# A change to a kernel

A Trainium2 kernel in raw Bass. Each change is traced through the code before it is run; then its result is given, and at the end why.

## The inputs

From the reference program:

~~~python
D_MODEL = 2048
BATCH = 1
SEQ = 1024
DEPTH = 1
DEC_BATCH = 8
DEC_SEQ = 4
PAST_LEN = 8192
PAGE_SIZE = 128
ML_H = 4
ML_W = D_MODEL // 2
ML_DH = ML_W // ML_H
SA_H = 4
SA_W = D_MODEL // 4
SA_DH = SA_W // SA_H
MEM_H = 4
MEM_W = D_MODEL // 4
MEM_DH = MEM_W // MEM_H
MIX_W = ML_W + SA_W + MEM_W
IDX_H = 8
IDX_D = 64
IDX_SCALE = (IDX_H * IDX_D) ** -0.5
TOPK_MAX = 256
N_MEM = 256
CHUNK = 64
Q_BLOCK = 128
ROPE_THETA = 10000.0
EPS = 1e-6
F32 = jnp.float32
IN_SPLITS = (
    ('ml_q', ML_W), ('ml_k', ML_W), ('ml_v', ML_W), ('ml_o', ML_W), ('ml_z', ML_W),
    ('ml_i', ML_H), ('ml_f', ML_H),
    ('sa_q', SA_W), ('sa_k', SA_W), ('sa_v', SA_W), ('sa_z', SA_W),
    ('idx_q', IDX_H * IDX_D), ('idx_k', IDX_D), ('idx_w', IDX_H),
    ('mem_q', MEM_W), ('mem_z', MEM_W),
)
IN_W = sum(w for _, w in IN_SPLITS)
kernel_name = 'hymba_mlstm_dsa_memory_decode_step'
_drawn_inputs = setup_inputs
def setup_inputs(seed: int = 0) -> dict:
    key = jax.random.key(seed)
    ks = jax.random.split(key, 24)
    n_pages = PAST_LEN // PAGE_SIZE
    n_used = DEC_BATCH * n_pages
    n_pool = n_used + (n_used + 3) // 4
    def nrm(k, shape, s=1.0):
        return s * jax.random.normal(k, shape, F32)
    page_table = jax.random.permutation(ks[10], n_pool)[:n_used].reshape(DEC_BATCH, n_pages).astype(jnp.int32)
    b_gates = jnp.concatenate([nrm(ks[14], (DEPTH, ML_H), 0.1), 3.0 + nrm(ks[15], (DEPTH, ML_H), 0.5)], axis=-1)
    return {
        'x_prompt': nrm(ks[0], (BATCH, SEQ, D_MODEL)),
        'x_sample': nrm(ks[1], (DEC_BATCH, DEC_SEQ, D_MODEL)),
        'state_mlstm_C': nrm(ks[2], (DEPTH, DEC_BATCH, ML_H, ML_DH, ML_DH), 0.05),
        'state_mlstm_n': nrm(ks[3], (DEPTH, DEC_BATCH, ML_H, ML_DH), 0.5),
        'state_mlstm_m': nrm(ks[4], (DEPTH, DEC_BATCH, ML_H)),
        'cache_k': nrm(ks[5], (DEPTH, n_pool, PAGE_SIZE, SA_H, SA_DH)),
        'cache_v': nrm(ks[6], (DEPTH, n_pool, PAGE_SIZE, SA_H, SA_DH)),
        'cache_kidx': nrm(ks[7], (DEPTH, n_pool, PAGE_SIZE, IDX_D)),
        'cache_mem_k': nrm(ks[8], (DEPTH, DEC_BATCH, N_MEM, MEM_H, MEM_DH)),
        'cache_mem_v': nrm(ks[9], (DEPTH, DEC_BATCH, N_MEM, MEM_H, MEM_DH)),
        'page_table': page_table,
        'mem_prompt': nrm(ks[11], (BATCH, N_MEM, D_MODEL)),
        'g_pre': 1.0 + nrm(ks[12], (DEPTH, D_MODEL), 0.05),
        'w_in': nrm(ks[13], (DEPTH, D_MODEL, IN_W), D_MODEL ** -0.5),
        'b_gates': b_gates,
        'g_head': 1.0 + nrm(ks[16], (DEPTH, ML_W), 0.05),
        'w_mem_k': nrm(ks[17], (DEPTH, D_MODEL, MEM_W), D_MODEL ** -0.5),
        'w_mem_v': nrm(ks[18], (DEPTH, D_MODEL, MEM_W), D_MODEL ** -0.5),
        'g_mem': 1.0 + nrm(ks[19], (DEPTH, D_MODEL), 0.05),
        'w_out': nrm(ks[20], (DEPTH, MIX_W, D_MODEL), MIX_W ** -0.5),
        'g_post': 1.0 + nrm(ks[21], (DEPTH, D_MODEL), 0.05),
    }
def setup_inputs(seed=0):
    import zlib
    import numpy as np
    out = dict(_drawn_inputs(seed))
    spreads = {}
    factors = {}
    for name, (base, spread) in spreads.items():
        noise = np.random.default_rng([zlib.crc32(name.encode()), seed]).standard_normal(out[name].shape)
        drawn = base * np.exp(spread * noise) if base else spread * noise
        out[name] = jnp.asarray(drawn.astype(out[name].dtype))
    for name, factor in factors.items():
        out[name] = (out[name] * factor).astype(out[name].dtype)
    return out
~~~

## The kernel

This version passes the check below. Parts that the changes do not touch are left out, as marked.

~~~python
import math
from contextlib import ExitStack
import numpy as np
import concourse.bass as bass
from concourse import mybir
F32 = mybir.dt.float32
I32 = mybir.dt.int32
U32 = mybir.dt.uint32
BF16 = mybir.dt.bfloat16
ALU = mybir.AluOpType
ACT = mybir.ActivationFunctionType
AX = mybir.AxisListType.X
P = 128
D = 2048
KT = D // P
SEQ = 1024
# ... lines 17 to 19 left out
QT = SEQ // P
# ... lines 21 to 26 left out
IDX_H, IDX_D = 8, 64
# ... lines 28 to 33 left out
C_Q, C_K, C_V, C_O, C_Z = (ML_W * j for j in range(5))
# ... lines 35 to 43 left out
T_Q, T_K, T_MQ, T_IQ, T_IK, T_SLOTS = 0, 4, 8, 12, 16, 17
NEG = -3.0e38
# ... lines 46 to 69 left out
class Program:
# ... lines 71 to 80 left out
    def run(self, stage):
        with ExitStack() as self.stage:
            self.in_stage = []
            stage(self)
            with self.nc.Block() as block:
                @block.sync
                def _(sp):
                    for s in self.in_stage:
                        sp.sem_clear(s)
    def sems(self, name, n):
        return [self.sem(f"{name}{j}") for j in range(n)]
    def sb(self, name, shape, dt=F32, at=None):
        return (at or self.outer).enter_context(self.nc.sbuf_tensor(name, shape, dt))
    def ps(self, name, shape, at, dt=F32):
        return at.enter_context(self.nc.psum_tensor(name, shape, dt))
    def scratch(self, name, shape, dt=F32):
        return self.nc.dram_tensor(name, shape, dt, kind="Internal").ap()
# ... lines 98 to 110 left out
class Gates:
    def __init__(self, k, st, wide):
        S = k.sem
# ... lines 114 to 119 left out
    def load(self, sp):
        k, ins, g_in = self.k, self.k.ins, self.loaded
        gi, gf, _, _, _, _, rst, isf = self.tables
        bg, m0, *_ = self.small
        for c, dst in ((C_I, gi), (C_F, gf)):
# ... lines 125 to 129 left out
    def store(self, sp):
        k, outs = self.k, self.k.outs
        gi, gf, lf, bb, mm, t1, _, _ = self.tables
# ... lines 133 to 140 left out
    def scalar(self, act, step):
        nc, g_abs, g_act = self.k.nc, self.steps, self.acted
        gi, _, lf, _, mm, t1, _, _ = self.tables
# ... lines 144 to 181 left out
        for (x, cs, n), (y, _, _) in zip(chunks(mm), chunks(bb)):
# ... lines 183 to 193 left out
        for (x, cs, n), (y, _, _), (z, _, _), (w, _, _) in zip(chunks(lf), chunks(bb), chunks(gi), chunks(gf)):
# ... lines 195 to 201 left out
class FirstProjection:
    MEM_K, MEM_V = -1, -2
    BLOCKS = [[(C_IQ, 288), (C_I, 8)], [(MEM_K, HW)], [(C_IQ + 288, 296)], [(MEM_V, HW)]]
# ... lines 205 to 217 left out
        at = 0
        for c0, n in self.BLOCKS[b]:
# ... lines 220 to 223 left out
    def quarter(self, w, j):
# ... lines 225 to 246 left out
def project_index(k):
    nc, ins, outs = k.nc, k.ins, k.outs
    S = k.sem
# ... lines 250 to 263 left out
    with ExitStack() as st:
        bank = [k.ps(f"bank{j}", [P, 512], st) for j in range(P_BANKS)]
# ... lines 266 to 269 left out
        area = k.area
# ... lines 271 to 289 left out
        at = 7 * TOK
# ... lines 291 to 322 left out
        def _(sp):
# ... lines 324 to 329 left out
            def load_first(part):
                s, dst = weights_of_piece(0, part)
                for c0, lo, hi in fp.pieces_of(0, 0, fp.WIDTH[0]):
                    sp.dma_start(dst[:, :, lo:hi], k.w_in_v[:, s, c0:c0 + hi - lo]).then_inc(w_first[part], 16)
            def load_w(b, part):
                c0, wd = fp.BLOCKS[b][0]
                s, dst = weights_of_piece(b, part)
# ... lines 337 to 342 left out
            def store(m):
# ... lines 344 to 346 left out
                c0 = fp.BLOCKS[b][0][0]
# ... lines 348 to 352 left out
                if t == QT:
                    for j in range(4):
                        lo, hi = fp.quarter(wd, j)
# ... lines 356 to 364 left out
            def load_r(n):
# ... lines 366 to 370 left out
                for dst, src in ((ix[0:r, u, :, :].rearrange("p h d -> p (h d)"), k.proj[rs, C_IQ:C_IW]),
                                 (cs2[0:r, u, :, :], ins["rot64"][rs, :, :])):
                    sp.dma_start(dst, src).then_inc(r_loaded[u], 16)
# ... lines 374 to 426 left out
        def _(pool):
# ... lines 428 to 435 left out
            for n in range(N_TILES):
                r0, r = fp.rows(n)
                who, dst = ("prompt", slice(r0, r0 + r)) if n < QT else ("sample", slice(0, NS))
                pool.wait_ge(ix_done, n + 1)
                nc.gpsimd.dma_start(outs[f"{who}_kidx"][dst, :], rix[0:r, IDX_H, :]).then_inc(kidx_stored, 16)
# ... lines 441 to 447 left out
        def _(dve):
# ... lines 449 to 483 left out
        def _(act):
# ... lines 485 to 497 left out
            def evacuate(m):
# ... lines 499 to 501 left out
                if fp.TILES[m][1] < QT:
                    nc.scalar.activation(pout[:, j, 0:wd], src[:, 0:wd], ACT.Copy).then_inc(copied, 1)
                else:
# ... lines 505 to 507 left out
                    nc.scalar.activation(pout[:, j, 0:last], src[:, 0:last], ACT.Copy).then_inc(copied, 1)
            def keep_group(n, g):
# ... lines 510 to 514 left out
                nc.scalar.activation(keep_at[0:m, s:s + wd, 0:r],
                                     rbank[g][0:m, 0:wd * P].rearrange("p (h q) -> p h q", q=P)[:, :, 0:r],
                                     ACT.Copy).then_inc(g_kept, 1)
# ... lines 518 to 521 left out
                act.dma_start(k.headT[:, T_IQ:T_IK, at_], keep_at[:, 0:4, 0:r]).then_inc(r_stored, 16)
                act.dma_start(k.headT[0:IDX_D, T_IK, at_], keep_at[0:IDX_D, 4, 0:r]).then_inc(r_stored, 16)
# ... lines 524 to 545 left out
        def _(pe):
# ... lines 547 to 568 left out
            def multiply(m, extra):
                b, t = fp.TILES[m]
                wd, dst, prior = width(m), bank_of(m), bank_before(m)
# ... lines 572 to 578 left out
                for c in range(KT):
# ... lines 580 to 587 left out
                    elif t == QT:
                        for j in range(4):
                            lo, hi = fp.quarter(wd, j)
# ... lines 591 to 613 left out
class Quads:
# ... lines 615 to 622 left out
        self.PLACES = [dict(zip(("X", "21", "12", "22"), (ring[(i - n) % 4] for i in range(4))), **{"11": 1})
                       for n in range(self.N)]
    def column(self, n):
        return self.ORDER[n][0]
    def function(self, n):
# ... lines 628 to 630 left out
    def shaped(self, n):
        return self.function(n) != ACT.Copy
    def shaped_before(self, n):
        return sum(self.shaped(i) for i in range(n))
    def uses(self, n, name):
        j = self.PLACES[n][name]
        return sum(self.PLACES[i][x] == j for i in range(n + 1) for x in ("11", "21", "12", "22"))
LIMITS_IN, MERGE_IN, START_IN, IDS_IN, ROTARY_IN, DOTS_IN = 4, 5, 7, 8, 9, 12
def select(k):
    nc, ins, outs = k.nc, k.ins, k.outs
    S = k.sem
    fq = Quads()
    const, small, pick_in = S("select_consts"), S("select_small"), S("pick_loaded")
    pages = k.pages
# ... lines 645 to 651 stand in the diff
    (causal_out,) = k.queue_sems("causal_stored", 1)
    counted, bias_set, limits_set, search_sem = k.sems("span_counted", 2), k.sems("search_bias_set", 2), S("limits_set"), S("search_order")
    cand_ready, starts_ready, list_ready, gc_ready = (
# ... lines 655 to 658 left out
    q_loaded, product, decoded = k.sems("quarter_loaded", 5), S("product_ready"), S("quad_decode_ready")
    first_read, sums_read, decode_read = S("first_products_read"), S("sums_read"), S("quad_decode_copied")
    w_sums, x_sums, shaped = S("weight_sums"), S("row_sums"), S("quad_shaped")
    quad_out, decode_out = k.sems("quad_stored", 4), S("quad_decode_stored")
    r_loaded, mq_in, sa_done, sa_ord = k.sems("rot_loaded", 2), S("dec_mq_loaded"), S("sa_rotated"), S("sa_rotary_order")
# ... lines 664 to 668 left out
    UNITS = 32
# ... lines 670 to 680 left out
    with ExitStack() as st:
        bank = [k.ps(f"sbank{j}", [P, 512], st) for j in range(8)]
        rbank = bank[5:7]
        pout = k.sb("pout_b", [P, 6, 512], at=st)
# ... lines 685 to 690 left out
        relu = flat[:, 0:2048].rearrange("p (m n) -> p m n", n=512)
# ... lines 692 to 695 left out
        kiT = pout[:, 4:6, :].rearrange("p a n -> p (a n)")
        qiT = spare[:, :].rearrange("p (u j n) -> p u j n", u=2, n=P)
        causal = spare[:, :].rearrange("p (t n) -> p t n", t=2)
# ... lines 699 to 703 left out
        iw = k.sb("iw", [P, 6, IDX_H], at=st)
        pick = k.sb("pick_sb", [P, 2, 8], at=st)
        nbias = k.sb("nbias", [P, DEC_T], at=st)
        kpos = k.sb("kpos_sb", [P, 512], at=st)
        qrel = k.sb("qrel_sb", [P, 2 * QT], at=st)
# ... lines 709 to 732 left out
        parts = (slice(0, 3), slice(3, 6))
# ... lines 734 to 738 left out
        cut = k.sb("cut", [P, 6], at=st)
        signs = [spare[:, 512 * j:512 * (j + 1)].bitcast(BF16) for j in range(2)]
        scratch, prefix = ss[:, 1024:2048], spare
# ... lines 742 to 747 stand in the diff
        rqk = f2[:, 0:1024].rearrange("p (h d) -> p h d", d=DH)
        ta = f2[:, 1024:2048].rearrange("p (a h d) -> p a h d", a=2, d=DH // 2)
        cs = spare[:, 512:768].rearrange("p (u a d) -> p u a d", u=2, a=2)
# ... lines 751 to 753 left out
        def items():
            for j in range(2):
                yield j, 2 + j, j, 0, (3 + j) * P
# ... lines 757 to 762 stand in the diff
            return range(3 * (n - ROTARY_IN), 3 * (n - ROTARY_IN) + 3) if 0 <= n - ROTARY_IN < 3 else ()
        def turned_before(n, phase):
            if phase in (3, 5) and rotated_in(n):
                return [rotated_in(n)[(phase - 3) // 2]]
            if phase == 1 and rotated_in(n - 1):
# ... lines 768 to 770 left out
        def _(sp):
            sp.dma_start(pick[:, :, :], ins["pick"].rearrange("p (s c) -> p s c", s=2)).then_inc(pick_in, 16)
            for s2 in range(2):
                half = slice(64 * s2, 64 * s2 + 64)
                for par in range(2):
                    sp.dma_start(qi4[half, par, :, :], k.headT[64 * par:64 * par + 64, T_IQ:T_IK, SEQ:TOK]
                                 ).then_inc(const, 16)
            sp.dma_start(ktn[0:64, :], k.headT[0:IDX_D, T_IK, SEQ:TOK]).then_inc(const, 16)
            for s2 in range(2):
                sp.dma_start(kiT[64 * s2:64 * s2 + 64, :], k.headT[0:IDX_D, T_IK, 0:SEQ]).then_inc(ki_in, 16)
            for name, dst in (("new_bias", nbias), ("qrel", qrel), ("slot0", slot0), ("cand_base", cbase)):
                sp.dma_start(dst[:], ins[name][:, :]).then_inc(small, 16)
            sp.dma_start(kpos[:], ins["kpos"][0:1, :].partition_broadcast(P)).then_inc(small, 16)
            sp.dma_start(new0[:], ins["new_ids"][0:1, 0:2 * NS].partition_broadcast(P)).then_inc(small, 16)
            sp.dma_start(iw[:, :, :], k.proj[2 * P:SEQ, C_IW:C_MQ].rearrange("(i p) h -> p i h", p=P)
                         ).then_inc(small, 16)
            for tile, u in ((2, 0), (3, 1)):
                sp.dma_start(qiT[:, u, :, :], k.headT[:, T_IQ:T_IK, tile * P:(tile + 1) * P]).then_inc(q_in[u], 16)
            def load_quarter(n, name):
                j = fq.PLACES[n][name]
                c, h = int(name[0]) - 1, int(name[1]) - 1
                c0 = fq.column(n) + 256 * h
                sp.dma_start(quarter[j], k.w_in_v[:, 8 * c:8 * c + 8, c0:c0 + 256]).then_inc(q_loaded[j], 16)
            load_quarter(0, "11")
            load_quarter(0, "21")
# ... lines 796 to 801 stand in the diff
                             ).then_inc(q_in[tile % 2], 16)
            def load_next(n, name):
                j = fq.PLACES[n][name]
                if n + 1 < NQ:
                    for x in ("11", "21", "12", "22"):
                        if fq.PLACES[n + 1][x] == j:
                            load_quarter(n + 1, x)
            def store_quad(n, kind, t):
                lower, right = kind in (1, 2), kind >= 2
                if kind == 0:
                    sp.wait_ge(first_read, 8 * n + 4 + t + 1)
                elif fq.shaped(n):
                    sp.wait_ge(shaped, 12 * fq.shaped_before(n) + 4 * (kind - 1) + t + 1)
                else:
                    sp.wait_ge(sums_read, 20 * n + 4 * (kind + 1) + t + 1)
                if fq.turned(n):
                    r0, j = 256 * (t % 2) + (SEQ // 2 if lower else 0), t // 2 + (2 if right else 0)
                    if fq.column(n) == C_MQ:
                        dst = k.headT[:, T_MQ + j, r0:r0 + 256]
                    else:
                        c0 = fq.column(n) - C_Q + P * j
                        dst = k.qT[c0:c0 + P, r0:r0 + 256]
                else:
                    r0, c0 = t * P + (SEQ // 2 if lower else 0), fq.column(n) + (256 if right else 0)
                    dst = k.proj[r0:r0 + P, c0:c0 + 256]
                sp.dma_start(dst, qout[:, t, :]).then_inc(quad_out[t], 16)
            def store_quad_decode(n):
                sp.wait_ge(decode_read, n + 1)
                c0 = fq.column(n)
# ... lines 831 to 833 left out
            def stored_by(n):
                for t in range(4):
                    sp.wait_ge(quad_out[t], 64 * n)
                sp.wait_ge(decode_out, 64 * n)
            def load_r(n):
# ... lines 839 to 842 left out
                for dst, src in ((qk[0:r, u, :, :].rearrange("p h d -> p (h d)"), k.proj[rs, C_SQ:C_SV]),
                                 (cs[0:r, u, :, :], ins["rot128"][rs, :, :])):
                    sp.dma_start(dst, src).then_inc(r_loaded[u], 16)
# ... lines 846 to 851 left out
            def quad(n):
# ... lines 853 to 857 left out
                sp.wait_ge(w_sums, 4 * n + 4)
                sp.wait_ge(product, 28 * n + 12)
# ... lines 860 to 865 left out
                sp.wait_ge(product, 28 * n + 16)
# ... lines 867 to 874 left out
                sp.wait_ge(product, 28 * n + 20)
# ... lines 876 to 879 left out
                sp.wait_ge(product, 28 * n + 24)
                load_next(n, "12")
                if n + 1 == NQ:
                    sp.wait_ge(r_stored, 16 * N_TILES)
                    sp.dma_start(k.kT, k.headT[:, T_K:T_K + H, 0:SEQ]).then_inc(k.keys_in, 16)
# ... lines 885 to 888 left out
                if n + 1 == NQ:
                    sp.wait_ge(product, 28 * n + 28)
# ... lines 891 to 915 left out
        def _(pool):
            pool.wait_ge(const, 16 * 5)
            for p in range(1, 4):
                if p >= 2:
                    pool.wait_ge(pages_turned, p - 1)
# ... lines 921 to 925 left out
                order(nc.gpsimd.memset(bits[:, j:j + 1], 1 << j))
            order(nc.gpsimd.memset(flip[:], -2147483648))
# ... lines 928 to 933 stand in the diff
            def settle(g, r):
                cs_ = parts[g]
                pool.wait_ge(counted[g], 3 * (r + 1))
                order.step(nc.gpsimd.tensor_tensor(over[:, cs_], count[:, cs_], least[:, cs_], ALU.subtract))
                if r == 0:
                    order.step(nc.gpsimd.tensor_scalar(level[:, cs_], over[:, cs_], 0.0, -2147483648.0, ALU.is_gt, ALU.mult))
                    order.step(nc.gpsimd.tensor_scalar(side[:, cs_], over[:, cs_], 0.0, 2.0, ALU.is_gt, ALU.mult))
                    order.step(nc.gpsimd.tensor_scalar(side[:, cs_], side[:, cs_], -1.0, None, ALU.add))
                else:
                    order.step(nc.gpsimd.tensor_tensor(over[:, cs_], over[:, cs_], side[:, cs_], ALU.mult))
                    order.step(nc.gpsimd.tensor_scalar(kept[:, cs_], over[:, cs_], 0.0, float(1 << (31 - r)), ALU.is_gt,
# ... lines 945 to 955 left out
            pool.wait_ge(causal_out, 16 * 2)
# ... lines 957 to 972 left out
            for n in range(N_TILES):
                r0, r = rows(n)
                who, dst = ("prompt", slice(r0, r0 + r)) if n < QT else ("sample", slice(0, NS))
# ... lines 976 to 996 left out
        def _(pe):
            def turn(n):
# ... lines 999 to 1001 left out
                if n:
                    pe.wait_ge(kt_a, n)
                for c in range(8):
                    if c == 4 and n:
                        pe.wait_ge(kt_v, n)
# ... lines 1007 to 1011 left out
                if n % 8 == 7:
                    pe.wait_ge(unit_turned, 2 * n + 2)
                    pe.sem_inc(pages_turned, 1)
            def dot(n):
                p = n // 8
                pe.wait_ge(kt_a, n + 1)
                pe.wait_ge(kt_v, n + 1)
# ... lines 1019 to 1022 left out
                for b2 in range(2):
                    half = slice(64 * b2, 64 * b2 + 64)
# ... lines 1025 to 1027 left out
            def total(n):
# ... lines 1029 to 1032 left out
                for h in range(2):
                    half = slice(64 * h, 64 * h + 64)
                    last = nc.tensor.matmul(bank[j][half, :], wz[:, 2 * p + h, half], relu[:, (n + h) % 4, :],
                                            start=p == 0, stop=p == 3)
                last.then_inc(summed, 1)
# ... lines 1038 to 1050 left out
            last.then_inc(dotted, 1)
            pe.wait_ge(relu_s, UNITS + 1)
            for p in range(4):
# ... lines 1054 to 1071 stand in the diff
            pe.wait_ge(relus, 84)
            at = None
            def quad_decode(n):
                for c in range(KT):
                    for j in range(4):
                        name = f"{1 + c // 8}{1 + j // 2}"
                        last = nc.tensor.matmul(bank[4][NS * j:NS * (j + 1), 0:P], k.xT[:, c, SEQ:TOK],
                                                at[name][:, c % 8, P * (j % 2):P * (j % 2 + 1)], start=c == 0,
                                                stop=c == KT - 1, skip_group_check=True)
                last.then_inc(decoded, 1)
# ... lines 1082 to 1094 left out
            def quad(n):
                nonlocal at
                at = {name: quarter[j] for name, j in fq.PLACES[n].items()}
                loaded = lambda name: pe.wait_ge(q_loaded[fq.PLACES[n][name]], 16 * fq.uses(n, name))
                upper, lower = 0, SEQ // 2
                of_x = lambda c0, r0: lambda c, a, b: k.xT[:, c0 + c, r0 + a:r0 + b]
                of = lambda x: lambda c, a, b: x[:, c, a:b]
                for phase, (x, name, first_) in enumerate((
                        (of_x(0, upper), "11", True), (of_x(8, upper), "21", False), (of(rows_b), "11", True),
                        (of_x(0, lower), "X", True), (of_x(8, lower), "21", False), (of(rows_a), "12", True),
# ... lines 1105 to 1110 stand in the diff
                        if phase == 0:
                            if opening:
                                loaded("11")
                            if n:
                                last_of = t | 1 if fq.turned(n - 1) else t
                                pe.wait_ge(sums_read, 20 * (n - 1) + 16 + last_of + 1)
                        if phase == 1:
                            if opening:
                                loaded("21")
                            pe.wait_ge(first_read, 8 * n + t + 1)
                        if phase == 2:
                            pe.wait_ge(first_read, 8 * n + 4 + t + 1)
                            if opening:
                                pe.wait_ge(w_sums, 4 * n + 2)
                                pe.wait_ge(x_sums, 2)
                        if phase >= 3:
                            pe.wait_ge(sums_read, 20 * n + 4 * (phase - 3) + t + 1)
                            if phase == 3 and opening:
                                pe.wait_ge(x_sums, 3)
                            if phase in (4, 5) and opening:
                                pe.wait_ge(w_sums, 4 * n + phase - 1)
                            if phase == 6 and opening:
                                pe.wait_ge(x_sums, 4)
                        if t == 3 and phase == 0:
# ... lines 1135 to 1138 left out
                            quad_decode(n)
                        for c in range(8):
                            if whole:
                                u = t // 2
                                last = nc.tensor.matmul(bank[2 * u][:, :], at[name][:, c, P * u:P * (u + 1)], x(c, 0, SEQ // 2),
                                                        start=first_ and c == 0, stop=c == 7, skip_group_check=True)
                            else:
# ... lines 1146 to 1151 stand in the diff
        def _(act):
            for n in range(UNITS):
                act.wait_ge(unit_turned, 2 * n + 1)
                if n >= 2:
                    act.wait_ge(dotted, n - 1)
                nc.scalar.activation(ktT[:, n % 2, 0:4, :].rearrange("p a b -> p (a b)"), bank[4][:, :],
                                     ACT.Copy).then_inc(kt_a, 1)
                if n:
                    act.wait_ge(dotted, n)
                    if n > 4:
                        act.wait_ge(summed, (n - 5) // 2 + 1)
                    nc.scalar.activation(relu[:, (n - 1) % 4, :], bank[6 + (n - 1) % 2][:, :],
                                         ACT.Relu).then_inc(relu_s, 1)
            n = UNITS
            act.wait_ge(dotted, n)
            act.wait_ge(summed, (n - 5) // 2 + 1)
            nc.scalar.activation(relu[:, (n - 1) % 4, :], bank[6 + (n - 1) % 2][:, :], ACT.Relu).then_inc(relu_s, 1)
            act.wait_ge(dotted, n + 1)
            nc.scalar.activation(rn[:], bank[6][:, 0:16], ACT.Relu).then_inc(relu_s, 1)
            act.wait_ge(summed, UNITS // 2)
            for m, tile, u, f, n in items():
# ... lines 1173 to 1182 stand in the diff
                    elif r or g:
                        act.wait_ge(counted[1 - g], 3 * (r + g - 1) + x + 2)
                    nc.scalar.activation(signs[j % 2][:, 0:widths[j]], spans[j], ACT.Sign,
                                         bias=bias[:, j:j + 1].bitcast(F32) if r else 0.0, scale=1.0,
                                         accum_out=count[:, j:j + 1]).then_inc(counted[g], 1)
            def tallies(n, at, number):
                for i in range(24 * n + at, min(24 * n + at + number, 64)):
                    tally(i % 2, i // 2)
            def keep_groups(q):
                r0, r = rows(q)
                place, at_ = 2 * q, slice(r0, r0 + r)
                if q:
                    act.wait_ge(r_stored, 16 * q)
                for g in range(3 if q == QT else 2):
                    act.wait_ge(g_turned, place + g + 1)
                    nc.scalar.activation(keep_at[:, 4 * g:4 * g + 4, 0:r],
                                         rbank[g % 2][:, :].rearrange("p (h q) -> p h q", q=P)[:, :, 0:r], ACT.Copy
                                         ).then_inc(g_kept, 1)
                top = T_IQ if q == QT else T_MQ
                act.wait_ge(g_kept, place + top // 4)
                act.dma_start(k.headT[:, 0:top, at_], keep_at[:, 0:top, 0:r]).then_inc(r_stored, 16)
            def quad(n):
# ... lines 1205 to 1226 stand in the diff
                        act.dma_start(k.sel[t * P:(t + 1) * P, 512 * f:512 * f + wd], chunk(m)[:, 0:wd]).then_inc(sel_out, 16)
                for q in turned_before(n, 3):
                    keep_groups(q)
                for kind in (2, 3, 4):
                    if kind == 3:
                        for q in turned_before(n, 5):
                            keep_groups(q)
                    for t in range(4) if fq.shaped(n) else ():
# ... lines 1235 to 1241 stand in the diff
        @block.vector
        def _(dve):
            order = Order(dve, order_sem)
            def keep_keys(n):
# ... lines 1246 to 1248 left out
                nc.vector.tensor_copy(ktT[:, n % 2, 4:8, :].rearrange("p a b -> p (a b)"),
                                      bank[5][:, :]).then_inc(kt_v, 1)
# ... lines 1251 to 1256 left out
            for p in range(4):
                for half in range(2):
                    for s2 in range(2):
                        c0 = 32 * (2 * half + s2) + 8 * p
# ... lines 1261 to 1264 left out
            for b in range(DEC_B):
                for s2 in range(2):
                    half = slice(64 * s2, 64 * s2 + 64)
                    c0 = 64 * (b % 2) + 32 * s2
# ... lines 1269 to 1276 left out
            dve.wait_ge(summed, UNITS // 2 + 1)
            dve.wait_ge(small, 16 * 7)
            for j in range(4):
                nc.vector.tensor_copy(ss[:, 512 * j:512 * (j + 1)], bank[j][:, :]).then_inc(s_copied, 1)
            nc.vector.tensor_tensor(ss[:, S_COLS - DEC_T:], bank[7][:, 0:4], nbias[:], ALU.add).then_inc(s_copied, 1)
            order(nc.vector.tensor_scalar(iw[:], iw[:], IDX_SCALE, None, ALU.mult))
            order(nc.vector.tensor_scalar(code[:], slot0[:], 4096.0, None, ALU.mult))
            dve.sem_inc(accs, 4)
            for m, tile, u, f, n in items():
                dst = chunk(m)[:, 0:n]
                nc.vector.tensor_scalar(dst, kpos[:, 0:n], qrel[:, 2 * tile + f:2 * tile + f + 1], NEG, ALU.is_gt,
                                        ALU.mult).then_inc(biased, 1)
                dve.wait_ge(biased, m + 1)
                for h in range(IDX_H):
# ... lines 1291 to 1302 stand in the diff
                elif what == 1:
                    order(nc.vector.tensor_copy(vals[:, 8 * i:8 * i + 8], m8s[:]))
                    order.step(nc.vector.max_index(c8s[:], m8s[:], ss[:]))
# ... lines 1306 to 1328 left out
            def mark(j):
# ... lines 1330 to 1335 left out
                nc.vector.tensor_scalar(spans[j], eq, -1.0, -NEG, ALU.add, ALU.mult).then_inc(sel_ready, 1)
# ... lines 1337 to 1372 left out
            def look_up(x, what):
                lo = slice(32 * x, 32 * x + 32)
# ... lines 1375 to 1406 left out
            def key_dots(n):
# ... lines 1408 to 1413 left out
                nc.vector.tensor_tensor(prod[:, n % 2, :], kg[:, c, :], qb[:, q, :], ALU.mult).then_inc(k_free, 1)
                dve.wait_ge(k_free, n + 1)
                nc.vector.tensor_reduce(k.sck[:, n % 2, 4 * (n // 2):4 * (n // 2) + 4],
# ... lines 1417 to 1422 stand in the diff
                if n == LIMITS_IN:
                    if s == 4:
# ... lines 1425 to 1447 left out
                if DOTS_IN <= n < DOTS_IN + 3 and s >= (12 if n == DOTS_IN else 4):
                    i = s - 12 if n == DOTS_IN else 16 + 24 * (n - DOTS_IN - 1) + s - 4
# ... lines 1450 to 1477 stand in the diff
                dve.wait_ge(w_sums, 4 * n + 2)
                dve.wait_ge(product, 28 * n + 8)
                weight_sum(at["21"], at["21"], at["11"], ALU.subtract)
                weight_sum(at["12"], at["22"], at["11"], ALU.subtract)
                for kind, (out, x) in enumerate(((part2, part2), (part3, part2), (qout, part2), (qout, part3), (qout, part2))):
                    for t in range(4):
                        dve.wait_ge(product, 28 * n + 4 * (kind + 2) + t + 1)
                        if kind == 1:
                            dve.wait_ge(sums_read, 20 * n + t + 1)
                        if kind >= 2:
                            dve.wait_ge(sums_read, 20 * n + 4 * (kind - 2 if kind == 3 else 0) + t + 1)
                            dve.wait_ge(quad_out[t], 16 * (4 * n + kind - 1))
                        nc.vector.tensor_tensor(out[:, t, :], x[:, t, :], product_at(n, t), ALU.add).then_inc(sums_read, 1)
# ... lines 1491 to 1498 left out
def attend_bc(k):
    nc, ins, outs = k.nc, k.ins, k.outs
    S = k.sem
# ... lines 1502 to 1507 left out
    mkd_late, dmq_in, dmq_set = k.sems("dec_memk_late", DEC_B - 5), S("dec_mq_loaded"), S("dec_mq_spread")
# ... lines 1509 to 1518 left out
    loaded = k.sems("tile_loaded", 2)
    w_in, y_out = k.sems("w_bc_loaded", O_B), k.sems("y_part_stored", 2)
# ... lines 1521 to 1530 left out
    with ExitStack() as st:
# ... lines 1532 to 1575 left out
        def _(sp):
            def load(t):
                rows, u = slice(t * P, (t + 1) * P), t % 2
                sp.dma_start(qT[:, u, :, :], k.headT[:, T_Q:T_Q + H, rows]).then_inc(loaded[u], 16)
                sp.dma_start(mq[:, u, :, :], k.headT[:, T_MQ:T_MQ + H, rows]).then_inc(loaded[u], 16)
# ... lines 1581 to 1583 left out
            sp.dma_start(dmq[:, :, :], k.headT[:, T_MQ:T_MQ + H, SEQ:TOK]).then_inc(dmq_in, 16)
# ... lines 1585 to 1657 left out
        def _(pool):
# ... lines 1659 to 1669 left out
        def _(pe):
# ... lines 1671 to 1851 left out
        def _(act):
# ... lines 1853 to 1924 left out
        def _(dve):
# ... lines 1926 to 2063 left out
UNITS = NCH * ML_H
# ... lines 2065 to 2069 left out
        at = [0]
# ... lines 2071 to 2082 left out
        at = slice(c * P, (c + 1) * P)
        sp.dma_start(self.q[:, r, :, :], k.qT[h * ML_D:(h + 1) * ML_D, at].rearrange("(c p) t -> p c t", p=P)
                     ).then_inc(self.loaded[r], 16)
        for dst, c0 in ((self.kk, C_K), (self.o, C_O), (self.z, C_Z)):
# ... lines 2087 to 2092 left out
def mix_out(k):
    nc, ins, outs = k.nc, k.ins, k.outs
    S = k.sem
# ... lines 2096 to 2131 left out
    with ExitStack() as st:
# ... lines 2133 to 2171 left out
        def _(sp):
# ... lines 2173 to 2247 left out
        def _(dve):
# ... lines 2249 to 2423 left out
        def _(act):
# ... lines 2425 to 2513 left out
        def _(pool):
# ... lines 2515 to 2601 left out
        def _(pe):
# ... lines 2603 to 2667 left out
            def decode(m):
# ... lines 2669 to 2677 left out
                if h == 0:
                    pe.wait_ge(q_slot, b + 1)
                    pe.wait_ge(d_col, m + ML_H)
                    for c in range(2):
                        for x in range(ML_H):
                            last = nc.tensor.matmul(dnum[NS * x:NS * (x + 1), 0:V1], dq1[:, b % 2, x, c, :],
                                                    ds[:, 4 * (b % 2) + x, c, :], start=False, stop=False,
                                                    skip_group_check=True)
# ... lines 2686 to 2768 left out
        k.headT = k.scratch("headT", [P, T_SLOTS, TOK])
# ... lines 2770 to 2786 left out
        k.area = k.sb("area", [P, 5 * D])
# ... lines 2788 to 2792 left out
                k.xT = k.sb("xT", [P, KT, TOK], at=xs)
# ... lines 2794 to 2871 left out
~~~

## The check

Each version is built for the chip and then run in the instruction-level simulator with its race detector on. The run must end, and the outputs must be finite and agree with the reference within bounds. A version can fail by a data race, a semaphore race, a deadlock, NaN or inf, wrong values, a read of memory that it has not written, or a refusal by the build. The simulator fills memory that was never written with NaN and refuses most reads of bytes that still belong to an earlier tile.

## Change 1, to the kernel above

~~~diff
--- before.py
+++ after.py
@@ -645,7 +645,7 @@
     pages_turned, kt_a, kt_v = S("pages_turned"), S("keysT_by_act"), S("keysT_by_dve")
     unit_turned, dotted, relu_s, summed = S("unit_turned"), S("unit_dotted"), S("unit_relu"), S("unit_summed")
     qz_ready, s_copied = S("qz_wz_ready"), S("decode_scores_copied")
-    ki_in, q_in, q_free = S("kiT_loaded"), k.sems("qiT_loaded", 2), S("qiT_free")
+    ki_again, ki_in, q_in, q_free = S("kiT_loaded_again"), S("kiT_loaded"), k.sems("qiT_loaded", 2), S("qiT_free")
     dots, relus, accs, biased = S("dots_ready"), S("relu_ready"), S("score_summed"), S("score_biased")
     order_sem = S("select_dve_order")
     causal_ready, sel_ready, (sel_out,) = S("causal_ready"), S("selection_ready"), k.queue_sems("selection_stored", 1)
@@ -742,6 +742,8 @@
         eighth = lambda x: x.rearrange("p (c n) -> p c n", c=8)
         fourth = lambda x: x.rearrange("p a n -> p (a n)").rearrange("p (c n) -> p c n", c=4)
         quarter = [eighth(flat[:, at:at + 2048]) for at in (6144, 4096, 8192, 10240, 12288)]
+        kiT_late = k.area[:, 6144:7168]
+        relu_i = k.area[:, 4096:6144].rearrange("p (m n) -> p m n", n=512)
         rows_a, rows_b, rows_d = eighth(k.area[:, 0:4096]), eighth(flat[:, 0:4096]), eighth(k.area[:, 4096:8192])
         part2, part3, qout = (fourth(pout[:, 2 * j:2 * j + 2, :]) for j in range(3))
         qk = f1.rearrange("p (u h d) -> p u h d", u=2, d=DH)
@@ -757,6 +759,9 @@
             for tile in range(4, QT):
                 for f in range(2):
                     yield 2 * tile - 6 + f, tile, tile % 2, f, min((tile + 1) * P - 512 * f, 512)
+        EARLY = [m for m, _, _, _, n in items() if n >= 3 * P]
+        lo_, hi_ = slice(0, SEQ // 2), slice(SEQ // 2, SEQ)
+        a11, a12, a21, a22 = (k.xT[:, c:c + 8, r] for r in (lo_, hi_) for c in (0, 8))
         def product_at(n, t):
             return bank[t // 2 * 2][:, 256 * (t % 2):256 * (t % 2) + 256] if fq.turned(n) else bank[t][:, 0:256]
         def rotated_in(n):
@@ -796,6 +801,9 @@
             sp.wait_ge(pages_turned, 3)
             load_quarter(0, "12")
             load_quarter(0, "22")
+            sp.wait_ge(pages_turned, 4)
+            for s2 in range(2):
+                sp.dma_start(kiT_late[64 * s2:64 * s2 + 64, :], k.headT[0:IDX_D, T_IK, 0:SEQ]).then_inc(ki_again, 16)
             for tile in range(4, QT):
                 sp.wait_ge(q_free, tile - 3)
                 sp.dma_start(qiT[:, tile % 2, :, :], k.headT[:, T_IQ:T_IK, tile * P:(tile + 1) * P]
@@ -928,6 +936,19 @@
             for j, n in enumerate(widths):
                 order(nc.gpsimd.memset(least[:, j:j + 1], 2.0 * TOPK - 1.5 - n))
             order.then()
+            pool.wait_ge(pages_turned, 4)
+            nc.gpsimd.tensor_tensor(rows_a, a21, a22, ALU.add).then_inc(x_sums, 1)
+            pool.wait_ge(summed, UNITS // 2 + 1)
+            pool.wait_ge(x_sums, 1)
+            nc.gpsimd.tensor_tensor(rows_b, rows_a, a11, ALU.subtract).then_inc(x_sums, 1)
+            at0 = fq.PLACES[0]
+            for name in ("12", "22"):
+                pool.wait_ge(q_loaded[at0[name]], 16)
+            pool.wait_ge(x_sums, 2)
+            nc.gpsimd.tensor_tensor(quarter[at0["X"]], quarter[at0["22"]], quarter[at0["12"]], ALU.subtract).then_inc(w_sums, 1)
+            pool.wait_ge(w_sums, 1)
+            nc.gpsimd.tensor_tensor(a21, a11, a21, ALU.subtract).then_inc(x_sums, 1)
+            pool.wait_ge(x_sums, 3)
             pool.wait_ge(causal_ready, 2)
             for t in range(2):
                 nc.gpsimd.dma_start(k.sel[t * P:(t + 1) * P, 0:512], causal[:, t, :]).then_inc(causal_out, 16)
@@ -1054,18 +1075,41 @@
                 last = nc.tensor.matmul(bank[7][:, 0:4], wz[:, 2 * p, :], rn[:, 4 * p:4 * p + 4],
                                         start=p == 0, stop=p == 3)
             last.then_inc(summed, 1)
+            def early(i):
+                at0 = fq.PLACES[0]
+                t, phase, half = i // 2 % 4, i // 8, i % 2
+                name, c0 = ("11", "21")[phase], 8 * phase
+                if i == 0:
+                    pe.wait_ge(s_copied, 5)
+                if t == 0 and half == 0:
+                    pe.wait_ge(q_loaded[at0[name]], 16)
+                if phase == 1 and half == 0:
+                    pe.wait_ge(first_read, t + 1)
+                for c in range(4 * half, 4 * half + 4):
+                    last = nc.tensor.matmul(bank[t][:, 0:256], k.xT[:, c0 + c, t * P:(t + 1) * P], quarter[at0[name]][:, c, :],
+                                            start=phase == 0 and c == 0, stop=c == 7, skip_group_check=True)
+                if half:
+                    last.then_inc(product, 1)
             pe.wait_ge(ki_in, 32)
-            pe.wait_ge(s_copied, 5)
+            pe.wait_ge(kt_a, UNITS)
+            pe.wait_ge(kt_v, UNITS)
             pe.sem_inc(relus, 4)
             for m, tile, u, f, n in items():
                 if f == 0:
                     pe.wait_ge(q_in[u], 16 * (tile // 2))
+                if m == EARLY[4]:
+                    pe.wait_ge(ki_again, 32)
                 for h in range(IDX_H):
                     half = slice(64 * (h % 2), 64 * (h % 2) + 64)
+                    if m == 0 and h == 3:
+                        pe.wait_ge(s_copied, 5)
                     pe.wait_ge(relus, m * 8 + h + 1)
-                    last = nc.tensor.matmul(bank[h % 4][:, 0:n], qiT[half, u, h // 2, :],
-                                            kiT[half, 512 * f:512 * f + n], start=True, stop=True)
+                    last = nc.tensor.matmul(bank[4 + h % 4][:, 0:n], qiT[half, u, h // 2, :],
+                                            (kiT if m < EARLY[4] else kiT_late)[half, 512 * f:512 * f + n], start=True,
+                                            stop=True)
                     last.then_inc(dots, 1)
+                    if m in EARLY and h % 4 == 3:
+                        early(2 * EARLY.index(m) + h // 4)
                 if f == 1 or tile < 4:
                     pe.wait_ge(dots, m * 8 + 8)
                     pe.sem_inc(q_free, 1)
@@ -1105,6 +1149,8 @@
                         (of(rows_d), "22", False))):
                     for q in turned_before(n, phase):
                         turn_groups(q)
+                    if n == 0 and phase < 2:
+                        continue
                     whole = fq.turned(n)
                     for t in (1, 3) if whole else range(4):
                         opening = t == 1 if whole else t == 0
@@ -1146,6 +1192,10 @@
                                 last = nc.tensor.matmul(bank[t][:, 0:256], x(c, t * P, (t + 1) * P), at[name][:, c, :],
                                                         start=first_ and c == 0, stop=c == 7, skip_group_check=True)
                         last.then_inc(product, 2 if whole else 1)
+            at = {name: quarter[j] for name, j in fq.PLACES[0].items()}
+            for name in ("12", "22"):
+                pe.wait_ge(q_loaded[fq.PLACES[0][name]], 16)
+            quad_decode(0)
             for n in range(NQ):
                 quad(n)
         @block.scalar
@@ -1173,10 +1223,16 @@
                 for h in range(IDX_H):
                     act.wait_ge(dots, m * 8 + h + 1)
                     act.wait_ge(accs, m * 8 + h + 1)
-                    nc.scalar.activation(relu[:, h % 4, 0:n], bank[h % 4][:, 0:n], ACT.Relu).then_inc(relus, 1)
+                    nc.scalar.activation(relu_i[:, h % 4, 0:n], bank[4 + h % 4][:, 0:n], ACT.Relu).then_inc(relus, 1)
+                if m in EARLY:
+                    kind, t = EARLY.index(m) // 4, EARLY.index(m) % 4
+                    act.wait_ge(product, 4 * kind + t + 1)
+                    nc.scalar.activation((part2, qout)[kind][:, t, :], product_at(0, t), ACT.Copy).then_inc(first_read, 1)
             def tally(g, r):
                 if r:
                     act.wait_ge(bias_set[g], r)
+                elif g == 0:
+                    act.wait_ge(causal_out, 16 * 2)
                 for x, j in enumerate(range(3 * g, 3 * g + 3)):
                     if x == 2:
                         act.wait_ge(counted[g], 3 * r + 1)
@@ -1205,22 +1261,24 @@
                 function = fq.function(n)
                 for kind, out in enumerate((part2, qout)):
                     for t in range(4):
-                        act.wait_ge(product, 28 * n + 4 * kind + t + 1)
-                        if kind == 0 and n:
-                            act.wait_ge(sums_read, 20 * (n - 1) + 16 + t + 1)
-                        if kind == 1:
-                            act.wait_ge(quad_out[t], 64 * n)
-                        nc.scalar.activation(out[:, t, :], product_at(n, t), function if kind else ACT.Copy
-                                             ).then_inc(first_read, 1)
+                        if n:
+                            act.wait_ge(product, 28 * n + 4 * kind + t + 1)
+                            if kind == 0:
+                                act.wait_ge(sums_read, 20 * (n - 1) + 16 + t + 1)
+                            else:
+                                act.wait_ge(quad_out[t], 64 * n)
+                            nc.scalar.activation(out[:, t, :], product_at(n, t), function if kind else ACT.Copy
+                                                 ).then_inc(first_read, 1)
                         if kind == 0 and t == 3:
                             act.wait_ge(decoded, n + 1)
                             act.wait_ge(decode_out, 64 * n)
                             nc.scalar.activation(pout_dec[:, :], bank[4][:, 0:P], function).then_inc(decode_read, 1)
-                        tallies(n, 4 * kind + t, 1)
+                        if n:
+                            tallies(n, 4 * kind + t, 1)
                     if kind == 0:
                         for q in turned_before(n, 1):
                             keep_groups(q)
-                tallies(n, 8, 16)
+                tallies(n, 8 if n else 0, 16 if n else 24)
                 if n == LIMITS_IN + 1:
                     for m, t, u, f, wd in items():
                         act.wait_ge(sel_ready, t - 1)
@@ -1235,7 +1293,6 @@
                         act.wait_ge(sums_read, 20 * n + 4 * kind + t + 1)
                         nc.scalar.activation(qout[:, t, :], qout[:, t, :], function).then_inc(shaped, 1)
             act.wait_ge(accs, 84)
-            act.wait_ge(causal_out, 16 * 2)
             for n in range(NQ):
                 quad(n)
             act.wait_ge(r_stored, 16 * N_TILES)
@@ -1291,12 +1348,13 @@
                     dve.wait_ge(relus, m * 8 + h + 5)
                     if h:
                         dve.wait_ge(accs, m * 8 + h + 4)
-                    nc.vector.scalar_tensor_tensor(dst, relu[:, h % 4, 0:n], iw[:, tile - 2, h:h + 1], dst, ALU.mult,
+                    nc.vector.scalar_tensor_tensor(dst, relu_i[:, h % 4, 0:n], iw[:, tile - 2, h:h + 1], dst, ALU.mult,
                                                    ALU.add).then_inc(accs, 1)
             dve.wait_ge(accs, 84)
-            for t in range(2):
-                nc.vector.tensor_scalar(causal[:, t, :], kpos[:], qrel[:, 2 * t:2 * t + 1], NEG, ALU.is_gt,
-                                        ALU.mult).then_inc(causal_ready, 1)
+            def causal_tiles():
+                for t in range(2):
+                    nc.vector.tensor_scalar(causal[:, t, :], kpos[:], qrel[:, 2 * t:2 * t + 1], NEG, ALU.is_gt,
+                                            ALU.mult).then_inc(causal_ready, 1)
             def candidates(i, what):
                 if what == 0:
                     order.step(nc.vector.max(m8s[:], ss[:]))
@@ -1417,6 +1475,10 @@
                                         prod[:, n % 2, :].rearrange("p (h d) -> p h d", h=H), AX, ALU.add
                                         ).then_inc(dots_s, 1)
             def choosing(n, s):
+                if n == 0 and s == 4:
+                    causal_tiles()
+                if n == 0 and s == 11:
+                    last_row_sum()
                 if n < LIMITS_IN and s >= 4:
                     i = 24 * n + s - 4
                     candidates(i // 3, i % 3)
@@ -1450,28 +1512,21 @@
                     key_dots(i)
             def weight_sum(out, x, y, op):
                 nc.vector.tensor_tensor(quarter[out], quarter[x], quarter[y], op).then_inc(w_sums, 1)
-            def row_sums():
-                lo, hi = slice(0, SEQ // 2), slice(SEQ // 2, SEQ)
-                a11, a12, a21, a22 = (k.xT[:, c:c + 8, r] for r in (lo, hi) for c in (0, 8))
-                dve.wait_ge(pages_turned, 4)
-                nc.vector.tensor_tensor(rows_a, a21, a22, ALU.add).then_inc(x_sums, 1)
-                dve.wait_ge(x_sums, 1)
-                nc.vector.tensor_tensor(rows_b, rows_a, a11, ALU.subtract).then_inc(x_sums, 1)
-                nc.vector.tensor_tensor(a21, a11, a21, ALU.subtract).then_inc(x_sums, 1)
-                dve.wait_ge(x_sums, 2)
+            def last_row_sum():
+                dve.wait_ge(x_sums, 3)
                 nc.vector.tensor_tensor(rows_d, a12, rows_b, ALU.subtract).then_inc(x_sums, 1)
             def quad(n):
                 at = fq.PLACES[n]
-                dve.wait_ge(product, 28 * n)
-                for name in ("12", "22"):
-                    dve.wait_ge(q_loaded[at[name]], 16 * fq.uses(n, name))
-                weight_sum(at["X"], at["22"], at["12"], ALU.subtract)
-                if n == 0:
-                    row_sums()
+                if n:
+                    dve.wait_ge(product, 28 * n)
+                    for name in ("12", "22"):
+                        dve.wait_ge(q_loaded[at[name]], 16 * fq.uses(n, name))
+                    weight_sum(at["X"], at["22"], at["12"], ALU.subtract)
                 for s in range(4):
                     choosing(n, s)
                 dve.wait_ge(w_sums, 4 * n + 1)
                 dve.wait_ge(product, 28 * n + 4)
+                dve.wait_ge(decoded, n + 1)
                 weight_sum(at["11"], at["X"], at["11"], ALU.add)
                 for s in range(4, 8):
                     choosing(n, s)
~~~

### Trace

1. The hunks, in order:
   - Semaphore `ki_again` is added.
   - `kiT_late` is area 6144:7168 and `relu_i` is area 4096:6144.
   - `EARLY` and the views `a11..a22` are added.
   - sp reloads the keys into `kiT_late`.
   - Pool takes over `rows_a`, `rows_b`, X and `a21`.
   - PE gains `early`, moves the index dots to banks 4-7, skips phases 0 and 1 of quad 0, and runs `quad_decode(0)` beforehand.
   - ACT uses `relu_i`, copies the early products, and moves both the `causal_out` wait and the tallies.
   - DVE moves the causal tiles and `rows_d`, and adds a `decoded` wait.

2. Item numbers. Items 0..9 have n = 384, 512, 512, 128, 512, 256, 512, 384, 512, 512. Dropping 128 and 256 gives EARLY = [0,1,2,4,6,7,8,9], which is eight entries with EARLY[4] = 6. `early(i)` runs for i = 0..15: i=0,1 is phase 0 bank 0, i=7 ends bank 3, and i=8 opens phase 1 bank 0. `product` rises on odd i and reaches 8. Quad 0 then skips exactly two phases of four, so its phase 2 begins at product 9, which is what DVE waits for with `28 * n + 4 * (kind + 2) + t + 1`.

3. Accumulation. Phase 0 starts at c==0; its c=4..7 continues in the same bank, while the intervening index matmuls go to banks 4-7. Phase 1 has start False, as the table entry `(of_x(8, upper), "21", False)` has. The sum is therefore unchanged. The first `first_read` wait comes at i=8, and ACT supplied that value after item 0.

4. Banks 4-7 at item 0. Could a matmul hit a bank still being read? Banks 4 and 5 are covered by the waits on `kt_a` and `kt_v` at UNITS = 32. Bank 6 is covered by `relu_s` UNITS+1. Bank 7 is read by DVE for the last scores, and h==3 waits `s_copied` 5 first. Banks 0-3 are opened only by `early`, whose first call, `early(0)`, also waits 5. At h=4 the wait on `relus` 5 (base 4 plus one) frees bank 4. ACT reads product bank t while PE's next early tile writes another bank, and phase 1 on bank t waits `first_read` t+1. No shared bank is left unordered.

5. Deadlock in the item loop. ACT finishes item 0's eight relus and then waits product 1. PE issues that at h==7, and beyond the waits passed before h = 0 needs only q_loaded, s_copied and earlier relus. Item 6: PE waits `ki_again` 32, and sp issues that load after pages_turned 4, ahead of the q_free loop. Item 9: ACT waits product 8, from i=15. No cycle appears.

6. Key overlap. `qout` is pout 4:6, the bytes of `kiT`. ACT first writes qout at EARLY index 4 after product 5, which follows every matmul of items 0..5 on PE. From item 6 the operand is `kiT_late`. The same DRAM rows are loaded on both 64-partition halves, and 32 covers both DMAs. The old keys are dead before the overwrite.

7. `part2` is pout 0:2, now written during item 0. A page-key tile could have lived there, since the allocation lines are left out. All its PE reads would precede the index dots on the in-order PE queue, and product 1 follows them. The long-lived score chunks cannot sit there, because the old quad 0 wrote part2 while they were still needed for the tallies. The same argument covers X and the three row buffers.

8. Area. `relu_i` and `kiT_late` lie within `rows_d` (4096:8192). DVE writes rows_d at choosing(0,11), after accs 84. The last DVE accumulate needed relus 84, and that needed dots 80, so both the relu and key reads are done. The reload waits pages_turned 4, the same count the old row sums used for area. What occupies area during the last page's dots is left out, so nothing printed shows a clash with rows_a at pages_turned 4.

9. Pool sums. rows_a is signalled as 1, then rows_b waits 1. rows_b writes flat 0:4096, where the decode relu sits, and waits summed 17, which PE raises after its last read. X waits x_sums 2 and both q_loaded. The in-place `a21` waits w_sums 1, which follows x_sums 2, so rows_a's read has finished. The Trainium skill's GPSIMD page warns that consecutive Pool instructions do not join the Q7 cores; here each dependent step has its semaphore wait. The operands are fp32 in SBUF with no PSUM, so they are legal for Pool.

10. Does anyone need the old `a21`? `early` reads columns 0:512 of xT, `quad_decode` reads SEQ:TOK, and phase 3 waits x_sums 3. DVE's rows_d reads a12 and rows_b after x_sums 3 and raises 4; PE needs 4 only at phase 6. With s = 11 reached ahead of the later products, DVE is not waiting on phase 6 first.

11. Weights of quad 0. `quad_decode(0)` needs the original 11, 21, 12 and 22. PE waited for 11 and 21 in early, and waits 12 and 22 explicitly. Product 4 now arrives long before the decode, so could DVE replace 11 too soon? `dve.wait_ge(decoded, n + 1)` closes that. Changes to 21 and 12 come later on DVE. For n≥1 the decode precedes the last product of phase 0, so the added wait cannot stall. Bank 4 for the decode follows relus 84.

12. Causal tiles. They share spare with qiT and `signs`. DVE writes them at choosing(0,4), after accs 84, so the qiT reads are over. Pool stores them, and ACT's first tally (g=0, r=0) waits causal_out 32 before writing signs. ACT's quad 0 needs only `decoded` before that tally. DVE reaches s=4 after w_sums 1, product 4 and decoded 1, none of which depend on the tally. The tally total stays 24: 8 + 16 before, `0, 24` now. No cycle.

13. Value check on the early copies. They use ACT.Copy for kind 1 and `early`'s matmuls an unturned layout, while quad uses `function` and `turned`. ORDER[0] is left out. A shaped or turned column there would give wrong values, but no printed line says it is one. The semaphore budget grows by one, and its total cannot be formed here.

14. Weighing. Every moved access found a wait. The riskiest is qout over kiT, closed by `kiT if m < EARLY[4] else kiT_late` with the product wait; next is 11's replacement, closed by the decoded wait. What remains rests on hidden layout lines only. The forecast is that the version completes with right values.

Verdict before the run: it passes the check (chance of passing: 84 in 100).

### Result

The version passed the check. It also gave the right result on a Trainium2 chip.

## Why change 1 passed

A near version failed with a data race:

~~~text
RaceCondition: Single-core race (core 0)
WRITE(pout_b) without proper synchronization with prior op READ(pout_b) which is PE instruction #1148, but this WRITE is only synchronized with PE instructions through #1145.
Prior Instruction I-4245 :  PE Matmult wait:S[relu_ready]>=67 out=[dt.float32@sbank6_set:[[512, 128], [1, 512]]] in=[dt.float32@pout_b_set+2048:[[3072, 64], [1, 512]], dt.float32@spare_set+640:[[1024, 64], [1, 128]]] start_tensor_calc=True stop_tensor_calc=True tile_size=(64, 128) tile_position=(0, 0)  update:S[dots_ready]++1
[cut]
~~~

From that version to this one:

~~~diff
--- before.py
+++ after.py
@@ -646,5 +646,5 @@
     unit_turned, dotted, relu_s, summed = S("unit_turned"), S("unit_dotted"), S("unit_relu"), S("unit_summed")
     qz_ready, s_copied = S("qz_wz_ready"), S("decode_scores_copied")
-    ki_in, q_in, q_free = S("kiT_loaded"), k.sems("qiT_loaded", 2), S("qiT_free")
+    ki_again, ki_in, q_in, q_free = S("kiT_loaded_again"), S("kiT_loaded"), k.sems("qiT_loaded", 2), S("qiT_free")
     dots, relus, accs, biased = S("dots_ready"), S("relu_ready"), S("score_summed"), S("score_biased")
     order_sem = S("select_dve_order")
@@ -743,4 +743,5 @@
         fourth = lambda x: x.rearrange("p a n -> p (a n)").rearrange("p (c n) -> p c n", c=4)
         quarter = [eighth(flat[:, at:at + 2048]) for at in (6144, 4096, 8192, 10240, 12288)]
+        kiT_late = k.area[:, 6144:7168]
         relu_i = k.area[:, 4096:6144].rearrange("p (m n) -> p m n", n=512)
         rows_a, rows_b, rows_d = eighth(k.area[:, 0:4096]), eighth(flat[:, 0:4096]), eighth(k.area[:, 4096:8192])
@@ -801,4 +802,7 @@
             load_quarter(0, "12")
             load_quarter(0, "22")
+            sp.wait_ge(pages_turned, 4)
+            for s2 in range(2):
+                sp.dma_start(kiT_late[64 * s2:64 * s2 + 64, :], k.headT[0:IDX_D, T_IK, 0:SEQ]).then_inc(ki_again, 16)
             for tile in range(4, QT):
                 sp.wait_ge(q_free, tile - 3)
@@ -1094,4 +1098,6 @@
                 if f == 0:
                     pe.wait_ge(q_in[u], 16 * (tile // 2))
+                if m == EARLY[4]:
+                    pe.wait_ge(ki_again, 32)
                 for h in range(IDX_H):
                     half = slice(64 * (h % 2), 64 * (h % 2) + 64)
@@ -1100,5 +1106,6 @@
                     pe.wait_ge(relus, m * 8 + h + 1)
                     last = nc.tensor.matmul(bank[4 + h % 4][:, 0:n], qiT[half, u, h // 2, :],
-                                            kiT[half, 512 * f:512 * f + n], start=True, stop=True)
+                                            (kiT if m < EARLY[4] else kiT_late)[half, 512 * f:512 * f + n], start=True,
+                                            stop=True)
                     last.then_inc(dots, 1)
                     if m in EARLY and h % 4 == 3:
~~~

The tightest spot is `qout` over `kiT`: both are pout 4:6. ACT now writes `qout` inside the item loop, first after item 6, while items 7 to 9 still need keys. `(kiT if m < EARLY[4] else kiT_late)` with EARLY[4] = 6 makes items 0..5 the only items that read their keys from pout. ACT's first `qout` write waits product 5, raised by the last matmul of `early(9)` in item 6 on the PE queue, so all those reads are done. `pe.wait_ge(ki_again, 32)` orders the reload before item 6.

The near version kept `kiT` for every item. Its message names a matmul with `relu_ready` 67 = 8*8+2+1: item 8, h = 2, bank 6, pout columns 2048:2560. The write is not named. It is likely ACT's copy after item 7 into `qout[:, 1, :]`, pout 2304:2560. That copy waits product 6, so it covers PE only through the last early matmul of item 7; the next three matmuls are h = 0, 1, 2 of item 8, which fits #1145 and #1148. Relus 67 is reached at item 7's seventh relu, before that copy.

The rule is from the message and code: an engine's write must be synchronized with every earlier read of its bytes by another engine, in this version by ACT's wait on `product`. The near version on a chip: not run.

The trace in hindsight. The forecast was right. Step 6 decided it: `qout` is pout 4:6, product 5 follows items 0..5, and 32 counts both reload DMAs. Recounting EARLY, products 8 and 9, relus 84 and dots 80 confirms the trace. Steps 7 and 8 rested on left-out layout lines for what page keys occupied, and step 13 left the unprinted ORDER[0] open. The pass and the right chip result settle those for this version: no clash appeared in the simulator, values were right, and the semaphore fitted. Step 10 took the place of s = 11 partly from left-out lines.

To carry over. When a buffer's first write is moved into a loop that still reads its alias, find the last reader under every name and check that the writer's wait covers it, and that any later trips read another copy whose load they wait for.
